# A change to a kernel

A Trainium2 kernel in Tile. Each change is traced through the code before it is run; then its result is given, and at the end why.

## The inputs

From the reference program:

~~~python
D_MODEL = 1024
BATCH = 1
SEQ = 1024
DEPTH = 1
DEC_BATCH = 1
DEC_SEQ = 32
PAST_LEN = 2048
CHUNK = 64
N_MEM = 256
EPS = 1e-6
A_HEADS = 4
A_HEAD_DIM = 128
A_WIDTH = A_HEADS * A_HEAD_DIM
B_WIDTH = D_MODEL
B_BLOCKS = 16
B_BLOCK_DIM = B_WIDTH // B_BLOCKS
CONV_W = 4
LRU_C = 8.0
C_HEADS = 4
C_HEAD_DIM = 128
C_WIDTH = C_HEADS * C_HEAD_DIM
N_BRANCH = 3
IN_COLS = 4 * A_WIDTH + 2 * B_WIDTH + 2 * C_WIDTH + N_BRANCH * D_MODEL
kernel_name = 'hybrid_hgrn2_rglru_memxattn_stream_step'
_drawn_inputs = setup_inputs
def setup_inputs(seed: int = 0) -> dict:
    key = jax.random.key(seed)
    ks = jax.random.split(key, 32)
    f32 = jnp.float32
    def nrm(k, shape, s):
        return jax.random.normal(k, shape, f32) * s
    u = jax.random.uniform(ks[19], (DEPTH, B_WIDTH), f32, 0.9, 0.999)
    sg = u ** (1.0 / LRU_C)
    return {
        'x_prompt': nrm(ks[0], (BATCH, SEQ, D_MODEL), 1.0),
        'x_sample': nrm(ks[1], (DEC_BATCH, DEC_SEQ, D_MODEL), 1.0),
        'mem_prompt': nrm(ks[2], (BATCH, N_MEM, D_MODEL), 1.0),
        'cache_mem_k': nrm(ks[3], (DEPTH, DEC_BATCH, N_MEM, C_HEADS, C_HEAD_DIM), 1.0),
        'cache_mem_v': nrm(ks[4], (DEPTH, DEC_BATCH, N_MEM, C_HEADS, C_HEAD_DIM), 1.0),
        'state_hgrn': nrm(ks[5], (DEPTH, DEC_BATCH, A_HEADS, A_HEAD_DIM, A_HEAD_DIM), 0.5),
        'state_conv': nrm(ks[6], (DEPTH, DEC_BATCH, CONV_W - 1, B_WIDTH), 1.0),
        'state_lru': nrm(ks[7], (DEPTH, DEC_BATCH, B_WIDTH), 0.5),
        'g_mix': 1.0 + nrm(ks[8], (DEPTH, D_MODEL), 0.05),
        'w_in': nrm(ks[9], (DEPTH, D_MODEL, IN_COLS), D_MODEL ** -0.5),
        'lb_logits': nrm(ks[10], (DEPTH + 1, A_WIDTH), 0.1),
        'g_a_out': 1.0 + nrm(ks[11], (DEPTH, A_WIDTH), 0.05),
        'w_a_down': nrm(ks[12], (DEPTH, A_WIDTH, D_MODEL), A_WIDTH ** -0.5),
        'w_conv': nrm(ks[13], (DEPTH, CONV_W, B_WIDTH), CONV_W ** -0.5),
        'b_conv': nrm(ks[14], (DEPTH, B_WIDTH), 0.01),
        'w_lru_r': nrm(ks[15], (DEPTH, B_BLOCKS, B_BLOCK_DIM, B_BLOCK_DIM), B_BLOCK_DIM ** -0.5),
        'b_lru_r': nrm(ks[16], (DEPTH, B_WIDTH), 0.01),
        'w_lru_i': nrm(ks[17], (DEPTH, B_BLOCKS, B_BLOCK_DIM, B_BLOCK_DIM), B_BLOCK_DIM ** -0.5),
        'b_lru_i': nrm(ks[18], (DEPTH, B_WIDTH), 0.01),
        'lru_lambda': jnp.log(sg) - jnp.log1p(-sg),
        'w_b_down': nrm(ks[20], (DEPTH, B_WIDTH, D_MODEL), B_WIDTH ** -0.5),
        'g_mem': 1.0 + nrm(ks[21], (DEPTH, D_MODEL), 0.05),
        'w_mem_k': nrm(ks[22], (DEPTH, D_MODEL, C_WIDTH), D_MODEL ** -0.5),
        'w_mem_v': nrm(ks[23], (DEPTH, D_MODEL, C_WIDTH), D_MODEL ** -0.5),
        'w_c_down': nrm(ks[24], (DEPTH, C_WIDTH, D_MODEL), C_WIDTH ** -0.5),
        'w_out': nrm(ks[25], (DEPTH, D_MODEL, D_MODEL), D_MODEL ** -0.5),
        'g_final': 1.0 + nrm(ks[26], (D_MODEL,), 0.05),
    }
def setup_inputs(seed=0):
    import zlib
    import numpy as np
    out = dict(_drawn_inputs(seed))
    spreads = {}
    factors = {'g_a_out': 3.702, 'b_lru_r': 21.387, 'b_lru_i': 8.0, 'cache_mem_k': 3.472}
    for name, (base, spread) in spreads.items():
        noise = np.random.default_rng([zlib.crc32(name.encode()), seed]).standard_normal(out[name].shape)
        drawn = base * np.exp(spread * noise) if base else spread * noise
        out[name] = jnp.asarray(drawn.astype(out[name].dtype))
    for name, factor in factors.items():
        out[name] = (out[name] * factor).astype(out[name].dtype)
    return out
~~~

## The kernel

This version passes the check below.

~~~python
from contextlib import ExitStack
import concourse.bass as bass
import concourse.tile as tile
from concourse import mybir
from concourse._compat import with_exitstack
F32 = mybir.dt.float32
F32R = mybir.dt.float32r
U32 = mybir.dt.uint32
AF = mybir.ActivationFunctionType
OP = mybir.AluOpType
AX = mybir.AxisListType
PS = bass.MemoryType.PSUM
D = 1024
NSMP = 32
GN = (384, 384, 288)
EPS = 1e-6
V_BCONV, V_BR, V_BI, V_LAM, V_WC, V_SC, V_SL, V_LB, V_GA = 0, 8, 16, 24, 32, 64, 88, 96, 104
NV = 108
C_QA, C_FA, C_VA, C_GA, C_XB, C_GB, C_QC, C_GC, C_ZA, C_ZB, C_ZC = (
    0, 512, 1024, 1536, 2048, 3072, 4096, 4608, 5120, 6144, 7168)
T_BUFS, T2_BUFS = 45, 24
@with_exitstack
def kernel_body(ctx: ExitStack, tc: tile.TileContext, I, O):
    nc = tc.nc
    const = ctx.enter_context(tc.tile_pool(name="const", bufs=1))
    hpool = ctx.enter_context(tc.tile_pool(name="hT", bufs=1))
    wpool = ctx.enter_context(tc.tile_pool(name="w", bufs=2))
    kvp = ctx.enter_context(tc.tile_pool(name="kv", bufs=6))
    small = ctx.enter_context(tc.tile_pool(name="small", bufs=6))
    dense = ctx.enter_context(tc.tile_pool(name="dense", bufs=3, space=PS))
    aux = ctx.enter_context(tc.tile_pool(name="aux", bufs=5, space=PS))
    ctx.enter_context(tc.manual_schedule())
    def copy_r(out, in_):
        nc.scalar.activation(out, in_, AF.Copy)
    def sub_r(out, a, hi, eng=None):
        (eng or nc.vector).tensor_tensor(out, a, hi.bitcast(F32), op=OP.subtract)
    def split(hi, lo, x, eng=None):
        copy_r(hi, x)
        sub_r(lo, x, hi, eng)
    def mms(ps, pairs):
        n = len(pairs)
        out = []
        for i, (ah, al, bh, bl) in enumerate(pairs):
            out.append((ps, ah, bh, i == 0, False))
            out.append((ps, ah, bl, False, False))
            out.append((ps, al, bh, False, i == n - 1))
        return out
    def issue(ms):
        for ps, a, b, st, sp in ms:
            nc.tensor.matmul(ps, a, b, start=st, stop=sp)
    def mm3(ps, pairs):
        issue(mms(ps, pairs))
    def abank(name):
        return aux.tile([128, 512], F32, tag="a", name=name)
    def dbank(name):
        return dense.tile([128, 512], F32, tag="d", name=name)
    slow, fast = [], []
    def advance(lst):
        for g in list(lst):
            try:
                next(g)
            except StopIteration:
                lst.remove(g)
    def start(gen, quick=False):
        (fast if quick else slow).append(gen)
    def slot(ms, after=None):
        if len(ms) > 12:
            h = len(ms) // 2
            issue(ms[:h])
            advance(fast)
            issue(ms[h:])
        else:
            issue(ms)
        advance(fast)
        advance(slow)
        if after is not None:
            after()
    loaded, prepped = {}, {}
    wtiles = []
    def wload(n):
        if n >= len(wtiles) or n in loaded:
            return
        src, r0, kt, c0 = wtiles[n]
        raw = wpool.tile([128, 8, 128], F32, tag="raw", name="wraw")
        nc.sync.dma_start(raw[:, :kt, :], src[r0:r0 + kt * 128, c0:c0 + 128].rearrange("(k p) c -> p k c", p=128))
        loaded[n] = raw
    def wprep(n, eng=None):
        if n >= len(wtiles) or n in prepped:
            return
        wload(n)
        raw = loaded.pop(n)
        kt = wtiles[n][2]
        hi = wpool.tile([128, 8, 128], F32R, tag="hi", name="whi")
        lo = wpool.tile([128, 8, 128], F32R, tag="lo", name="wlo")
        split(hi[:, :kt, :], lo[:, :kt, :], raw[:, :kt, :], eng)
        loaded[n] = None
        prepped[n] = (hi, lo)
        wload(n + 1)
        wload(n + 2)
    wcur = [0]
    def wtile(slots, eng=None):
        n = wcur[0]
        wcur[0] += 1
        wprep(n, eng)
        w = prepped[n]
        for i, (mk, after) in enumerate(slots):
            def then(i=i, after=after):
                if i == 0:
                    wprep(n + 1, eng)
                if after is not None:
                    after()
            slot(mk(w), then)
    ident = const.tile([128, 128], F32, name="ident")
    neghalf = const.tile([128, 1], F32, name="neghalf")
    nc.gpsimd.memset(neghalf, -0.5)
    nc.gpsimd.memset(ident, 1.0)
    nc.gpsimd.affine_select(ident, ident, pattern=[[1, 128]], compare_op=OP.is_equal, fill=0.0,
                            base=0, channel_multiplier=-1)
    def rsqrt(ss, n, scale):
        v = small.tile([128, 1], F32, tag="rsv", name="rsv")
        r = small.tile([128, 1], F32, tag="rsr", name="rsr")
        nc.gpsimd.tensor_scalar(v[:n], ss[:n], scale, EPS, op0=OP.mult, op1=OP.add)
        nc.gpsimd.tensor_tensor(r[:n], v[:n], neghalf[:n], op=OP.pow)
        return r
    w_in = I["w_in"][0]
    for wname in ("w_mem_k", "w_mem_v"):
        for j in range(4):
            wtiles.append((I[wname][0], 0, 8, j * 128))
    def plan_b(i):
        wtiles.append((w_in, 0, 8, C_XB + i * 128))
        wtiles.append((w_in, 0, 8, C_GB + i * 128))
    def plan_down(src, r0, zoff, ahead):
        if zoff is not None:
            for it in range(ahead):
                wtiles.append((w_in, 0, 8, zoff + it * 128))
        for it in range(8):
            if zoff is not None and it + ahead < 8:
                wtiles.append((w_in, 0, 8, zoff + (it + ahead) * 128))
            wtiles.append((src, r0, 4, it * 128))
    AH_B, AH_A, AH_C = 3, 3, 3
    for i in range(5):
        plan_b(i)
    plan_down(I["w_b_down"][0], 0, None, 0)
    for i in range(5, 8):
        plan_b(i)
    plan_down(I["w_b_down"][0], 512, C_ZB, AH_B)
    for j in range(4):
        for c in (C_FA, C_VA, C_QA, C_GA):
            wtiles.append((w_in, 0, 8, c + j * 128))
    plan_down(I["w_a_down"][0], 0, C_ZA, AH_A)
    for j in range(4):
        for c in (C_GC, C_QC):
            wtiles.append((w_in, 0, 8, c + j * 128))
    plan_down(I["w_c_down"][0], 0, C_ZC, AH_C)
    hh = [hpool.tile([128, 8, GN[g]], F32R, name=f"hh{g}") for g in range(3)]
    hl = [hpool.tile([128, 8, GN[g]], F32R, name=f"hl{g}") for g in range(3)]
    kvt = [kvp.tile([128, 3, 128], F32, tag="t", name=f"kvt{i}") for i in range(6)]
    def kv(u):
        return kvt[u // 3][:, u % 3, :]
    VT = const.tile([128, NV], F32, name="VT")
    sneg = const.tile([128, 8], F32, name="sneg")
    spos = const.tile([128, 8], F32, name="spos")
    lb = const.tile([128, 4], F32, name="lb")
    oml = const.tile([128, 4], F32, name="oml")
    def vcol(i):
        return VT[:, i:i + 1]
    with tc.tile_pool(name="ph0", bufs=3, reuse_waits="tile") as ph0:
        def bcast(src, name):
            t = ph0.tile([128, D], F32, tag=name, bufs=1, name=name)
            nc.sync.dma_start(t, bass.AP(tensor=src.tensor, offset=src.offset, ap=[[0, 128], [1, D]]))
            return t
        gts = {}
        xsrc = [I["x_prompt"][0, t * 128:(t + 1) * 128, :] for t in range(8)] + [I["x_sample"][0]]
        jobs = [(I["mem_prompt"][0, t * 128:(t + 1) * 128, :], 128, "gm", hh[2], hl[2], t * 128) for t in range(2)]
        jobs += [(xsrc[t], 128 if t < 8 else NSMP, "gx", hh[t // 3], hl[t // 3], (t % 3) * 128) for t in range(9)]
        xts, hts, rss, pts = {}, {}, {}, {}
        def n_load(s):
            src, n = jobs[s][0], jobs[s][1]
            xts[s] = ph0.tile([128, D], F32, tag="xt", name="xt")
            nc.sync.dma_start(xts[s][:n], src)
        def n_sq(s):
            n = jobs[s][1]
            ht = hts[s] = ph0.tile([128, D], F32, tag="ht", name="ht")
            ss = small.tile([128, 1], F32, tag="ss", name="ss")
            nc.scalar.activation(ht[:n], xts[s][:n], AF.Square, scale=1.0 / 32.0, accum_out=ss[:n])
            rss[s] = rsqrt(ss, n, 1.0)
        def n_mul(s):
            n = jobs[s][1]
            nc.vector.scalar_tensor_tensor(hts[s][:n], xts[s][:n], rss[s][:n], gts[jobs[s][2]][:n],
                                           op0=OP.mult, op1=OP.mult)
        def n_tr(s):
            n = jobs[s][1]
            pts[s] = []
            for q in range(2):
                pt = abank("pt").rearrange("p (k c) -> p k c", c=128)
                for kk in range(4):
                    k = q * 4 + kk
                    nc.tensor.transpose(pt[:, kk, :n], hts[s][:n, k * 128:(k + 1) * 128], ident[:n, :n])
                pts[s].append(pt)
        def n_out(s):
            _, n, _, dh, dl, off = jobs[s]
            for q in range(2):
                pt = pts[s][q]
                a, b = dh[:, q * 4:q * 4 + 4, off:off + n], dl[:, q * 4:q * 4 + 4, off:off + n]
                copy_r(a, pt[:, :, :n])
                sub_r(b, pt[:, :, :n], a)
        warm = ph0.tile([128, 1], F32, bufs=1, name="warm")
        nc.scalar.activation(warm, neghalf, AF.Square)
        n_load(0)
        gts["gm"] = bcast(I["g_mem"], "gm")
        n_load(1)
        wload(0)
        n_load(2)
        gts["gx"] = bcast(I["g_mix"], "gx")
        wload(1)
        nj = len(jobs)
        def norm_step(s):
            if s < nj:
                n_sq(s)
            if 0 <= s - 1 < nj:
                n_mul(s - 1)
                n_tr(s - 1)
            if 2 <= s + 2 < nj and s >= 1:
                n_load(s + 2)
            if 0 <= s - 2 < nj:
                n_out(s - 2)
        vt = ph0.tile([NV, 128], F32, bufs=1, name="vt")
        def load_vecs():
            for r, s in ((V_BCONV, I["b_conv"][0]), (V_BR, I["b_lru_r"][0]), (V_BI, I["b_lru_i"][0]),
                         (V_LAM, I["lru_lambda"][0]), (V_SL, I["state_lru"][0, 0]), (V_GA, I["g_a_out"][0])):
                nc.sync.dma_start(vt[r:r + s.shape[0] // 128, :], s.rearrange("(r c) -> r c", c=128))
            nc.sync.dma_start(vt[V_WC:V_WC + 32, :], I["w_conv"][0].rearrange("j (r c) -> (j r) c", c=128))
            nc.sync.dma_start(vt[V_SC:V_SC + 24, :], I["state_conv"][0, 0].rearrange("j (r c) -> (j r) c", c=128))
            nc.sync.dma_start(vt[V_LB:V_LB + 8, :], I["lb_logits"].rearrange("j (r c) -> (j r) c", c=128))
        def vec_consts():
            pt = abank("ptvec")
            nc.tensor.transpose(pt[:, :NV], vt, ident[:NV, :NV])
            nc.vector.tensor_copy(VT, pt[:, :NV])
            yield
            lam = VT[:, V_LAM:V_LAM + 8]
            ab, e, q, q2, acc, mx = (ph0.tile([128, 8], F32, bufs=1, name=f"tq{i}") for i in range(6))
            l0, l1 = VT[:, V_LB:V_LB + 4], VT[:, V_LB + 4:V_LB + 8]
            t0, t1, m4 = (ph0.tile([128, 4], F32, bufs=1, name=f"tl{i}") for i in range(3))
            nc.vector.tensor_scalar(ab, lam, -1.0, None, op0=OP.mult)
            nc.vector.tensor_scalar(mx, ab, 0.0, None, op0=OP.max)
            nc.vector.tensor_tensor(ab, ab, lam, op=OP.max)
            nc.vector.tensor_tensor(m4, l0, l1, op=OP.max)
            nc.vector.tensor_tensor(t0, l0, m4, op=OP.subtract)
            nc.vector.tensor_tensor(t1, l1, m4, op=OP.subtract)
            yield
            nc.scalar.activation(e, ab, AF.Exp, scale=-1.0)
            nc.scalar.activation(t0, t0, AF.Exp)
            nc.scalar.activation(t1, t1, AF.Exp)
            yield
            nc.vector.tensor_tensor(t1, t0, t1, op=OP.add)
            nc.vector.reciprocal(t1, t1)
            nc.vector.tensor_tensor(lb, t0, t1, op=OP.mult)
            nc.vector.tensor_scalar(oml, lb, -1.0, 1.0, op0=OP.mult, op1=OP.add)
            nc.vector.tensor_scalar(q, e, 2.0, None, op0=OP.add)
            nc.vector.reciprocal(q, q)
            nc.vector.tensor_tensor(q, q, e, op=OP.mult)
            nc.vector.tensor_tensor(q2, q, q, op=OP.mult)
            nc.vector.memset(acc, 1.0 / 15.0)
            for c in (13, 11, 9, 7, 5, 3, 1):
                nc.vector.tensor_tensor(acc, acc, q2, op=OP.mult)
                nc.vector.tensor_scalar(acc, acc, 1.0 / c, None, op0=OP.add)
            nc.vector.tensor_tensor(acc, acc, q, op=OP.mult)
            nc.vector.scalar_tensor_tensor(acc, acc, 2.0, mx, op0=OP.mult, op1=OP.add)
            nc.vector.tensor_scalar(spos, acc, 8.0, None, op0=OP.mult)
            nc.vector.tensor_scalar(sneg, acc, -8.0, None, op0=OP.mult)
        def mem_evac(which, j, ps):
            cm = ph0.tile([128, 2, 128], F32, tag="cm", name="cm")
            nc.scalar.activation(cm, ps[:, :256].rearrange("p (a b) -> p a b", b=128), AF.Copy)
            yield
            pt = abank("ptm").rearrange("p (k c) -> p k c", c=128)
            for h in range(2):
                nc.tensor.transpose(pt[:, h, :], cm[:, h, :], ident)
            om = ph0.tile([128, 2, 128], F32, tag="om", name="om")
            nc.vector.tensor_copy(om, pt[:, 0:2, :])
            for h in range(2):
                nc.gpsimd.tensor_copy(kv(j * 4 + which * 2 + h), (cm if which == 0 else om)[:, h, :])
            yield
            nc.sync.dma_start(O[5 + which][0, 0, :, j, :].rearrange("(a p) d -> p a d", p=128), om)
        for s in range(4):
            norm_step(s)
        wprep(0)
        load_vecs()
        def feed():
            for s in range(4, 10):
                norm_step(s)
                yield
        start(feed())
        for n in range(8):
            which, j = divmod(n, 4)
            ps = dbank("psmem")
            def mk(w, ps=ps):
                return mms(ps[:, :256], [(w[0][:, k, :], w[1][:, k, :], hh[2][:, k, :256], hl[2][:, k, :256])
                                         for k in range(8)])
            if n == 3:
                start(vec_consts())
            wtile([(mk, lambda which=which, j=j, ps=ps: start(mem_evac(which, j, ps)))],
                  nc.gpsimd if n % 2 else None)
        pre = {}
        w = prepped[wcur[0]]
        for g in range(2):
            ps = pre[g] = dbank("psxb")[:, :GN[g]]
            mm3(ps, [(w[0][:, k, :], w[1][:, k, :], hh[g][:, k, :], hl[g][:, k, :]) for k in range(8)])
            if g == 0:
                norm_step(10)
                advance(slow)
        norm_step(11)
        norm_step(12)
        while slow:
            advance(slow)
    tp = ctx.enter_context(tc.tile_pool(name="t", bufs=1, reuse_waits="tile"))
    phase = ExitStack()
    def next_phase(name, bufs):
        phase.close()
        return phase.enter_context(tc.tile_pool(name=name, bufs=bufs, reuse_waits="tile"))
    def T(g, name, dt=F32):
        if g < 2:
            return tp.tile([128, 384], dt, tag="t", bufs=T_BUFS, name=name)
        return tp.tile([128, 288], dt, tag="t2", bufs=T2_BUFS, name=name)
    def inproj_slots(name, out, after=None):
        r = []
        for g in range(3):
            def mk(w, g=g):
                if g in pre:
                    out[name, g] = pre.pop(g)
                    return []
                ps = dbank(name)[:, :GN[g]]
                out[name, g] = ps
                return mms(ps, [(w[0][:, k, :], w[1][:, k, :], hh[g][:, k, :], hl[g][:, k, :]) for k in range(8)])
            r.append((mk, (lambda g=g: after(g)) if after else None))
        return r
    def prod_split(x, g):
        ph, pl = T(g, "ph", F32R), T(g, "pl", F32R)
        split(ph, pl, x)
        return ph, pl
    bp = next_phase("bp", 1)
    ST = const.tile([128, 64], F32, name="ST")
    stv = ST.rearrange("p (r i) -> p i r", i=8)
    scv = VT[:, V_SC:V_SC + 24].rearrange("p (j r) -> p r j", r=8)
    graw = [bp.tile([128, 128], F32, name=f"graw{i}") for i in range(2)]
    for t in graw:
        nc.gpsimd.memset(t, 0.0)
    def gate_load(i):
        if i < 8:
            for t, nm in ((0, "w_lru_r"), (1, "w_lru_i")):
                for b in range(2):
                    s = slice(b * 64, b * 64 + 64)
                    nc.sync.dma_start(graw[t][s, s], I[nm][0, 2 * i + b])
    gate_load(0)
    merged = [[None] * 3 for _ in range(8)]
    prods_b = {}
    def branch_b(i):
        R = {}
        xc, xh, xl, pr, pi, r, ig, th, sg, gw = {}, {}, {}, {}, {}, {}, {}, {}, {}, []
        prev = [None]
        def evac_x(g):
            ps, npr = R["psxb", g], (384 if g < 2 else 256)
            xbp = bp.tile([128, 388], F32, tag="xbp", bufs=2, name="xbp")
            xc[g] = T(g, "xc")
            nc.scalar.activation(xc[g], ps, AF.Identity, scale=vcol(V_WC + 24 + i), bias=vcol(V_BCONV + i))
            nc.scalar.activation(xbp[:, 3:3 + npr], ps[:, :npr], AF.Copy)
            if g == 0:
                nc.gpsimd.memset(xbp[:, 0:3], 0.0)
            else:
                nc.gpsimd.tensor_copy(xbp[:, 0:3], prev[0][:, 384:387])
            segs = [(0, 0, npr)]
            if g == 2:
                nc.scalar.activation(xbp[:, 262:294], ps[:, 256:288], AF.Copy)
                nc.gpsimd.tensor_copy(xbp[:, 259:262], scv[:, i, :])
                segs.append((259, 256, 32))
                nc.gpsimd.tensor_copy(stv[:, i, 0:3], xbp[:, 256:259])
                nc.gpsimd.tensor_copy(stv[:, i, 4:7], xbp[:, 291:294])
            prev[0] = xbp
            for j in range(3):
                for si, so, sn in segs:
                    nc.vector.scalar_tensor_tensor(xc[g][:, so:so + sn], xbp[:, si + j:si + j + sn],
                                                   vcol(V_WC + j * 8 + i), xc[g][:, so:so + sn],
                                                   op0=OP.mult, op1=OP.add)
        def splitx(g):
            xh[g], xl[g] = T(g, "xh", F32R), T(g, "xl", F32R)
            split(xh[g], xl[g], xc[g])
        def gates(g):
            n = GN[g]
            pr[g], pi[g] = abank("pr")[:, :n], abank("pi")[:, :n]
            mm3(pr[g], [(gw[0][0], gw[0][1], xh[g], xl[g])])
            mm3(pi[g], [(gw[1][0], gw[1][1], xh[g], xl[g])])
        def sigs(g):
            r[g], ig[g], th[g] = T(g, "r"), T(g, "ig"), T(g, "th")
            nc.scalar.activation(r[g], pr[g], AF.Sigmoid, bias=vcol(V_BR + i))
            nc.scalar.activation(ig[g], pi[g], AF.Sigmoid, bias=vcol(V_BI + i))
            nc.scalar.activation(th[g], r[g], AF.Tanh, scale=spos[:, i:i + 1])
            nc.gpsimd.tensor_tensor(ig[g], ig[g], xc[g], op=OP.mult)
        def evac_g(g):
            sg[g] = T(g, "sgb")
            nc.scalar.activation(sg[g], R["psgb", g], AF.Sigmoid)
            nc.vector.tensor_tensor(sg[g], sg[g], R["psgb", g], op=OP.mult)
        def chain():
            for t in range(2):
                gh = bp.tile([128, 128], F32R, tag=f"gh{t}", name="gh")
                gl = bp.tile([128, 128], F32R, tag=f"gl{t}", name="gl")
                split(gh, gl, graw[t])
                gw.append((gh, gl))
            gate_load(i + 1)
            evac_x(0)
            yield
            splitx(0)
            evac_x(1)
            yield
            gates(0)
            splitx(1)
            evac_x(2)
            yield
            sigs(0)
            gates(1)
            splitx(2)
            evac_g(0)
            yield
            sigs(1)
            gates(2)
            evac_g(1)
            yield
            sigs(2)
            evac_g(2)
            yield
            for g in range(3):
                nc.scalar.activation(r[g], r[g], AF.Exp, scale=sneg[:, i:i + 1])
                nc.gpsimd.tensor_tensor(xc[g], r[g], r[g], op=OP.mult)
                nc.vector.scalar_tensor_tensor(th[g], xc[g], 1.0, th[g], op0=OP.add, op1=OP.mult)
            yield
            hprev = 0.0
            for g in range(3):
                nc.scalar.activation(th[g], th[g], AF.Sqrt)
                if g == 0:
                    nc.gpsimd.memset(th[g][:, 0:1], 1.0)
                nc.vector.tensor_tensor(ig[g], ig[g], th[g], op=OP.mult)
                hs, a, u, npr = xc[g], r[g], ig[g], (384 if g < 2 else 256)
                nc.vector.tensor_tensor_scan(hs[:, :npr], a[:, :npr], u[:, :npr], hprev, op0=OP.mult, op1=OP.add)
                hprev = hs[:, npr - 1:npr]
                if g == 2:
                    nc.vector.tensor_tensor_scan(hs[:, 256:288], a[:, 256:288], u[:, 256:288], vcol(V_SL + i),
                                                 op0=OP.mult, op1=OP.add)
                    nc.gpsimd.tensor_copy(ST[:, 24 + i:25 + i], hs[:, 255:256])
                    nc.gpsimd.tensor_copy(ST[:, 56 + i:57 + i], hs[:, 287:288])
            yield
            out = []
            for g in range(3):
                nc.vector.tensor_tensor(sg[g], sg[g], xc[g], op=OP.mult)
                out.append(prod_split(sg[g], g))
            prods_b[i] = out
        wtile(inproj_slots("psxb", R, lambda g: start_now(chain()) if g == 0 else None))
        wtile(inproj_slots("psgb", R))
    def start_now(gen):
        next(gen)
        start(gen)
    nlo = [0]
    def down(prods, zoff, mode, ahead, fp=None):
        zs = {}
        def ztile(it):
            R = {}
            zs[it] = {}
            def after(g):
                s = zs[it][g] = T(g, "sz")
                nc.scalar.activation(s, R["psz", g], AF.Sigmoid)
            wtile(inproj_slots("psz", R, after))
        def evac(it, g, ps):
            if mode == "first":
                m = merged[it][g] = T(g, "m")
                nc.scalar.activation(m, ps, AF.Copy)
                return
            m, z = merged[it][g], zs[it][g]
            if mode == "second":
                nc.vector.tensor_tensor(m, m, ps, op=OP.add)
                nc.gpsimd.tensor_tensor(m, m, z, op=OP.mult)
                return
            nc.vector.tensor_tensor(z, z, ps, op=OP.mult)
            if mode == "mid":
                nc.gpsimd.tensor_tensor(m, m, z, op=OP.add)
                return
            nc.vector.tensor_tensor(m, m, z, op=OP.add)
            ph = T(g, "mhi", F32R)
            if nlo[0] < 12 and not (g < 2 and it % 2):
                pl = (kvp if nlo[0] % 2 else fp).tile([128, 384], F32R, tag="t", name="mlo")[:, :GN[g]]
                nlo[0] += 1
            else:
                pl = T(g, "mlo", F32R)
            split(ph, pl, m)
            merged[it][g] = (ph, pl)
        if zoff is not None:
            for it in range(ahead):
                ztile(it)
        if fp is not None:
            assert not slow and not fast, (slow, fast)
            fp = fp()
        for it in range(8):
            if zoff is not None and it + ahead < 8:
                ztile(it + ahead)
            if mode == "last" and it + ahead == 8:
                start(wout_prep())
            slots = []
            for g in range(3):
                box = {}
                def mk(w, g=g, box=box):
                    ps = box["ps"] = dbank("psdn")[:, :GN[g]]
                    return mms(ps, [(w[0][:, k, :], w[1][:, k, :], prods[k][g][0], prods[k][g][1]) for k in range(4)])
                slots.append((mk, lambda it=it, g=g, box=box: evac(it, g, box["ps"])))
            wtile(slots)
    for i in range(5):
        branch_b(i)
    down([prods_b[i] for i in range(4)], None, "first", 0)
    for i in range(5, 8):
        branch_b(i)
    so = const.tile([64, 128], F32, name="so")
    def state_out():
        for _ in range(5):
            yield
        pt = abank("ptst")
        nc.tensor.transpose(pt[:64, :128], ST, ident)
        nc.vector.tensor_copy(so, pt[:64, :128])
        yield
        for r0, nr, dst in ((0, 24, O[3][0, 0].rearrange("j (r c) -> (j r) c", c=128)),
                            (24, 8, O[4][0, 0].rearrange("(r c) -> r c", c=128)),
                            (32, 24, O[8][0, 0].rearrange("j (r c) -> (j r) c", c=128)),
                            (56, 8, O[9][0, 0].rearrange("(r c) -> r c", c=128))):
            nc.sync.dma_start(dst, so[r0:r0 + nr, :])
    start(state_out())
    class Lazy:
        def __init__(self, f):
            self.f = f
        def __getitem__(self, k):
            return self.f(k)
    down(Lazy(lambda k: prods_b[4 + k]), C_ZB, "second", AH_B)
    ap = next_phase("ap", 2)
    bd = ap.tile([128, 128], F32, bufs=1, name="bd")
    nc.gpsimd.memset(bd, 1.0)
    nc.gpsimd.affine_select(bd, bd, pattern=[[1, 128]], compare_op=OP.is_ge, fill=0.0,
                            base=0, channel_multiplier=-1)
    nc.gpsimd.memset(bd[0:64, 64:128], 0.0)
    attm = [ap.tile([128, 128], F32, bufs=1, name=f"attm{i}") for i in range(2)]
    for t in attm:
        nc.gpsimd.memset(t, 0.0)
    rm = ap.tile([128, 384], F32, bufs=1, name="rm")
    nc.gpsimd.memset(rm, 1.0)
    nc.gpsimd.memset(rm.rearrange("p (c t) -> p c t", t=64)[:, :, 0:1], 0.0)
    natt = [0]
    prods_a = {}
    def branch_a(j):
        R = {}
        f, lf, b, eb, kg, kd, va, qg, sg, el = {}, {}, {}, {}, {}, {}, {}, {}, {}, {}
        vs = ap.tile([32, 128], F32, tag="vs", name="vs")
        S0 = ap.tile([128, 128], F32, tag="S0", bufs=1, name="S0")
        def c64(t, g):
            nf = 6 if g < 2 else 4
            return t[:, :nf * 64].rearrange("p (c t) -> p c t", t=64), nf
        def ev_va(g):
            vT = T(g, "vT")
            nc.scalar.activation(vT, R["psva", g], AF.Copy)
            va[g] = vT
        def tr_va(g):
            n, vT = GN[g], va[g]
            pt = abank("ptv")
            for c in range(0, n, 128):
                m = min(128, n - c)
                nc.tensor.transpose(pt[:m, c:c + 128], vT[:, c:c + m], ident)
            v = va[g] = T(g, "v")
            w = min(n, 384) if g < 2 else 256
            nc.vector.tensor_copy(v[:, :w], pt[:, :w])
            if g == 2:
                nc.vector.tensor_copy(vs, pt[:32, 256:384])
        def ev_qa(g):
            q = qg[g] = T(g, "q")
            nc.scalar.activation(q, R["psqa", g], AF.Sigmoid)
            nc.vector.tensor_tensor(q, q, R["psqa", g], op=OP.mult)
            nc.vector.tensor_tensor(q, q, eb[g], op=OP.mult)
        def ev_ga(g):
            s = sg[g] = T(g, "sga")
            nc.scalar.activation(s, R["psga", g], AF.Sigmoid)
            nc.vector.tensor_tensor(s, s, R["psga", g], op=OP.mult)
        def chain():
            nc.sync.dma_start(S0, I["state_hgrn"][0, 0, j])
            for g in range(3):
                f[g] = T(g, "f")
                nc.scalar.activation(f[g], R["psfa", g], AF.Sigmoid)
                nc.vector.tensor_scalar(f[g], f[g], oml[:, j:j + 1], lb[:, j:j + 1], op0=OP.mult, op1=OP.add)
                if g < 2:
                    yield
            yield
            for g in range(3):
                lf[g], b[g] = T(g, "lf"), T(g, "b")
                nc.scalar.activation(lf[g], f[g], AF.Ln)
                nc.vector.tensor_tensor_scan(b[g], rm[:, :GN[g]], lf[g], 0.0, op0=OP.mult, op1=OP.add)
                nc.gpsimd.tensor_scalar(f[g], f[g], -1.0, 1.0, op0=OP.mult, op1=OP.add)
            ev_va(0)
            yield
            for g in range(3):
                eb[g], kg[g] = T(g, "eb"), T(g, "kg")
                nc.scalar.activation(eb[g], b[g], AF.Exp)
                nc.scalar.activation(kg[g], b[g], AF.Exp, scale=-1.0)
                bv, nf = c64(b[g], g)
                lv, _ = c64(lf[g], g)
                nc.vector.tensor_tensor(lv, bv[:, :, 63:64].to_broadcast([128, nf, 64]), bv, op=OP.subtract)
                if g == 2:
                    nc.vector.tensor_scalar(lf[g][:, 256:288], b[g][:, 256:288], -1.0, b[g][:, 287:288],
                                            op0=OP.mult, op1=OP.add)
            tr_va(0)
            ev_va(1)
            yield
            for g in range(3):
                kd[g] = lf[g]
                nc.scalar.activation(kd[g], lf[g], AF.Exp)
                ev, nf = c64(eb[g], g)
                el[g] = small.tile([128, 8], F32, tag="el", bufs=6, name="el")
                nc.gpsimd.tensor_copy(el[g][:, :nf], ev[:, :, 63])
                if g == 2:
                    nc.gpsimd.tensor_copy(el[g][:, 4:5], eb[g][:, 287:288])
                nc.vector.tensor_tensor(kg[g], kg[g], f[g], op=OP.mult)
                nc.gpsimd.tensor_tensor(kd[g], kd[g], f[g], op=OP.mult)
            tr_va(1)
            ev_va(2)
            yield
            tr_va(2)
            ev_qa(0)
            yield
            start(hgrn(), True)
            ev_qa(1)
            yield
            ev_qa(2)
            yield
            for g in range(3):
                ev_ga(g)
                yield
        def hgrn():
            qg2, kd2, elp, on = {}, {}, {}, {}
            def prep(g):
                npair = 3 if g < 2 else 2
                w = npair * 128
                qg2[g], kd2[g] = T(g, "qg2"), T(g, "kd2")
                v4 = lambda t: t[:, :w].rearrange("p (c h t) -> p c h t", h=2, t=64)
                eh = el[g][:, :2 * npair].rearrange("p (c h) -> p c h", h=2)
                bc = lambda h: eh[:, :, h:h + 1].to_broadcast([128, npair, 64])
                nc.gpsimd.tensor_scalar(v4(kd2[g])[:, :, 1, :], v4(kd[g])[:, :, 1, :], 1.0, 0.0, op0=OP.mult, op1=OP.add)
                nc.gpsimd.tensor_tensor(v4(kd2[g])[:, :, 0, :], v4(kd[g])[:, :, 0, :], bc(1), op=OP.mult)
                nc.gpsimd.tensor_scalar(v4(qg2[g])[:, :, 0, :], v4(qg[g])[:, :, 0, :], 1.0, 0.0, op0=OP.mult, op1=OP.add)
                nc.gpsimd.tensor_tensor(v4(qg2[g])[:, :, 1, :], v4(qg[g])[:, :, 1, :], bc(0), op=OP.mult)
                elp[g] = small.tile([128, 4], F32, tag="elp", name="elp")
                nc.gpsimd.tensor_tensor(elp[g][:, :npair], eh[:, :, 0], eh[:, :, 1], op=OP.mult)
            units = [(g, c) for g in range(3) for c in range(3)]
            nu = len(units)
            pu, po, at, kt, rs, Ss = {}, {}, {}, {}, {}, {-1: None}
            def geo(u):
                g, c = units[u]
                smp = g == 2 and c == 2
                return g, c, smp, (32 if smp else 128), slice(c * 128, c * 128 + (32 if smp else 128))
            def u0(u):
                g, c, smp, m, sl = geo(u)
                p = pu[u] = abank("pu")
                nc.tensor.matmul(p[:m, 0:m], kg[g][:, sl], qg[g][:, sl], start=True, stop=True)
                if not smp:
                    c0 = c * 128
                    nc.tensor.matmul(p[0:64, 128:192], kd[g][:, c0:c0 + 64], qg[g][:, c0 + 64:c0 + 128],
                                     start=True, stop=True)
                nc.tensor.transpose(p[:m, 192:320], kd[g][:, sl] if smp else kd2[g][:, sl], ident)
            def u1(u):
                g, c, smp, m, sl = geo(u)
                a = at[u] = attm[u % 2]
                nc.vector.copy_predicated(a[:m, :m], bd[:m, :m].bitcast(U32), pu[u][:m, 0:m])
                if not smp:
                    nc.vector.tensor_copy(a[0:64, 64:128], pu[u][0:64, 128:192])
                kt[u] = ap.tile([128, 128], F32, tag="kt", name="kt")
                nc.scalar.activation(kt[u][:m], pu[u][:m, 192:320], AF.Copy)
            def u2(u):
                g, c, smp, m, sl = geo(u)
                vv = vs if smp else va[g][:, sl]
                S = S0 if smp else Ss[u - 1]
                po[u] = abank("po")
                nc.tensor.matmul(pu[u][:, 320:448], kt[u][:m], vv, start=True, stop=True)
                nc.tensor.matmul(po[u][:m, 0:128], at[u][:m, :m], vv, start=True, stop=(S is None))
                if S is not None:
                    nc.tensor.matmul(po[u][:m, 0:128], qg[g][:, sl] if smp else qg2[g][:, sl], S,
                                     start=False, stop=True)
            def u3(u):
                g, c, smp, m, sl = geo(u)
                S = S0 if smp else Ss[u - 1]
                Sn = Ss[u] = ap.tile([128, 128], F32, tag="S", bufs=3, name="S")
                if S is None:
                    nc.vector.tensor_copy(Sn, pu[u][:, 320:448])
                else:
                    dec = el[g][:, 4:5] if smp else elp[g][:, c:c + 1]
                    nc.vector.scalar_tensor_tensor(Sn, S, dec, pu[u][:, 320:448], op0=OP.mult, op1=OP.add)
                if smp:
                    nc.sync.dma_start(O[7][0, 0, j], Sn)
                elif u == 7:
                    nc.sync.dma_start(O[2][0, 0, j], Sn)
                sq = ap.tile([128, 128], F32, tag="sq", bufs=1, name="sq")
                ss = small.tile([128, 1], F32, tag="ss", name="ss")
                nc.scalar.activation(sq[:m], po[u][:m, 0:128], AF.Square, accum_out=ss[:m])
                rs[u] = rsqrt(ss, m, 1.0 / 128.0)
            def u4(u):
                g, c, smp, m, sl = geo(u)
                if c == 0:
                    on[g] = T(0, "on")
                nc.vector.tensor_scalar(on[g][:m, c * 128:c * 128 + 128], po[u][:m, 0:128], rs[u][:m], None, op0=OP.mult)
            def fin(g):
                n = GN[g]
                pot = abank("pot")
                for c in range(3):
                    m = 32 if (g == 2 and c == 2) else 128
                    nc.tensor.transpose(pot[:, c * 128:c * 128 + m], on[g][:m, c * 128:c * 128 + 128], ident[:m, :m])
                s = sg[g]
                nc.vector.scalar_tensor_tensor(s, pot[:, :n], vcol(V_GA + j), s, op0=OP.mult, op1=OP.mult)
                prods_a[j][g] = prod_split(s, g)
            prods_a[j] = {}
            prep(0)
            yield
            yield
            for t in range(nu + 4):
                if t < nu:
                    u0(t)
                if 0 <= t - 1 < nu:
                    u2(t - 1)
                if 0 <= t - 2 < nu:
                    u4(t - 2)
                if 0 <= t - 1 < nu:
                    u3(t - 1)
                if t < nu:
                    u1(t)
                if t in (1, 3):
                    prep((t + 1) // 2)
                if t >= 5 and (t - 5) % 3 == 0:
                    fin((t - 5) // 3)
                yield
        wtile(inproj_slots("psfa", R, lambda g: start_now(chain()) if g == 0 else None))
        wtile(inproj_slots("psva", R))
        wtile(inproj_slots("psqa", R))
        wtile(inproj_slots("psga", R))
    for j in range(4):
        branch_a(j)
    down(Lazy(lambda k: prods_a[k]), C_ZA, "mid", AH_A)
    scl = 128.0 ** -0.5
    cp = next_phase("cp", 1)
    prods_c = {}
    def branch_c(j):
        R, q, sg, W = {}, {}, {}, {}
        def ev_gc(g):
            s = sg[g] = T(g, "sgc")
            nc.scalar.activation(s, R["psgc", g], AF.Tanh, scale=0.5)
            nc.vector.scalar_tensor_tensor(s, s, 1.0, R["psgc", g], op0=OP.add, op1=OP.mult)
        def ev_qc(g):
            q[g] = (T(g, "qh", F32R), T(g, "ql", F32R))
            split(q[g][0], q[g][1], R["psqc", g])
            if g == 2:
                W["qs"] = cp.tile([128, 32], F32, tag="qsm", name="qsm")
                nc.vector.tensor_copy(W["qs"], R["psqc", 2][:, 256:288])
        def kvsplit(w):
            h = cp.tile([128, 2, 128], F32R, tag=f"m{w}h", name="mh")
            l = cp.tile([128, 2, 128], F32R, tag=f"m{w}l", name="ml")
            for u in range(2):
                split(h[:, u], l[:, u], kv(j * 4 + w * 2 + u))
            W[w] = (h.rearrange("p a d -> p (a d)"), l.rearrange("p a d -> p (a d)"))
        def chain():
            W["ck"] = cp.tile([128, 2, 128], F32, tag="ck", name="ck")
            nc.sync.dma_start(W["ck"], I["cache_mem_k"][0, 0, :, j, :].rearrange("(a p) d -> p a d", p=128))
            for g in range(3):
                ev_gc(g)
                if g == 2:
                    kvsplit(0)
                yield
            ptc = abank("ptc")
            for a in range(2):
                nc.tensor.transpose(ptc[:, a * 128:(a + 1) * 128], W["ck"][:, a, :], ident)
            ev_qc(0)
            W["ckt"] = cp.tile([128, 256], F32, tag="ckt", name="ckt")
            nc.vector.tensor_copy(W["ckt"], ptc[:, :256])
            yield
            start(attn())
            ev_qc(1)
            yield
            W["cv"] = cp.tile([128, 2, 128], F32, tag="cv", name="cv")
            nc.sync.dma_start(W["cv"], I["cache_mem_v"][0, 0, :, j, :].rearrange("(a p) d -> p a d", p=128))
            kvsplit(1)
            ev_qc(2)
            yield
        def attn():
            prods_c[j] = {}
            ex, prt, po = {}, {}, {}
            def units(g):
                return [(c * 128, 128) for c in range(3 if g < 2 else 2)] + ([(256, 32)] if g == 2 else [])
            def scores(g):
                pa, pb = abank("pssa"), abank("pssb")
                reg = [pa[:, 0:256], pa[:, 256:512], pb[:, 0:256]]
                for i, (c0, m) in enumerate(units(g)):
                    ps = reg[i]
                    if m == 128:
                        mm3(ps, [(q[g][0][:, c0:c0 + 128], q[g][1][:, c0:c0 + 128], W[0][0], W[0][1])])
                    else:
                        nc.tensor.matmul(ps[:m], W["qs"], W["ckt"], start=True, stop=True)
                for i, (c0, m) in enumerate(units(g)):
                    mx = small.tile([128, 1], F32, tag="mx", name="mx")
                    nc.vector.reduce_max(mx[:m], reg[i][:m], axis=AX.X)
                    nb = small.tile([128, 1], F32, tag="nb", name="nb")
                    nc.gpsimd.tensor_scalar(nb[:m], mx[:m], -scl, None, op0=OP.mult)
                    ex[g, i] = cp.tile([128, 256], F32, tag="ex", bufs=3, name="ex")
                    sm = small.tile([128, 1], F32, tag="sm", name="sm")
                    nc.scalar.activation(ex[g, i][:m], reg[i][:m], AF.Exp, scale=scl, bias=nb[:m], accum_out=sm[:m])
                    ex[g, i, "s"] = sm
            def scale_(g):
                for i, (c0, m) in enumerate(units(g)):
                    ri = small.tile([128, 1], F32, tag="ri", name="ri")
                    nc.vector.reciprocal(ri[:m], ex[g, i, "s"][:m])
                    nc.vector.tensor_scalar(ex[g, i][:m], ex[g, i][:m], ri[:m], None, op0=OP.mult)
            def trans(g):
                npr = 384 if g < 2 else 256
                prt[g] = []
                for a in range(2):
                    pt = abank("ptp")
                    for i, (c0, m) in enumerate(units(g)):
                        nc.tensor.transpose(pt[:, c0:c0 + m], ex[g, i][:m, a * 128:(a + 1) * 128], ident[:m, :m])
                    h_, l_ = T(g, "prh", F32R), T(g, "prl", F32R)
                    split(h_[:, :npr], l_[:, :npr], pt[:, :npr])
                    if g == 2:
                        W["pr", a] = cp.tile([128, 32], F32, tag=f"prs{a}", name="prs")
                        nc.vector.tensor_copy(W["pr", a], pt[:, 256:288])
                    prt[g].append((h_[:, :npr], l_[:, :npr]))
            def pv(g):
                npr = 384 if g < 2 else 256
                po[g] = abank("poc")
                mm3(po[g][:, :npr], [(W[1][0][:, a * 128:a * 128 + 128], W[1][1][:, a * 128:a * 128 + 128],
                                      prt[g][a][0], prt[g][a][1]) for a in range(2)])
                if g == 2:
                    for a in range(2):
                        nc.tensor.matmul(po[g][:, 256:288], W["cv"][:, a, :], W["pr", a], start=(a == 0), stop=(a == 1))
                s = sg[g]
                nc.vector.scalar_tensor_tensor(s, s, 0.5, po[g][:, :GN[g]], op0=OP.mult, op1=OP.mult)
                prods_c[j][g] = prod_split(s, g)
            scores(0)
            yield
            scale_(0)
            trans(0)
            yield
            pv(0)
            scores(1)
            yield
            scale_(1)
            trans(1)
            yield
            pv(1)
            scores(2)
            yield
            scale_(2)
            trans(2)
            yield
            pv(2)
        wtile(inproj_slots("psgc", R, lambda g: start_now(chain()) if g == 0 else None))
        wtile(inproj_slots("psqc", R))
    for j in range(4):
        branch_c(j)
    wo_at = [(c // 3, (c % 3) * 128) if c < 6 else (2, (c - 6) * 128) for c in range(8)]
    xs = [I["x_prompt"][0, t * 128:(t + 1) * 128, :] for t in range(8)] + [I["x_sample"][0]]
    os_ = [O[0][0, t * 128:(t + 1) * 128, :] for t in range(8)] + [O[1][0]]
    xf = {}
    G = {}
    def wout_prep():
        raws = {}
        def ld(c):
            if c < 8:
                raws[c] = wpool.tile([128, 8, 128], F32, tag="raw", name="wraw")
                nc.sync.dma_start(raws[c], I["w_out"][0, :, c * 128:(c + 1) * 128].rearrange("(k p) c -> p k c", p=128))
        ld(0)
        ld(1)
        yield
        for c in range(8):
            g, o = wo_at[c]
            split(hh[g][:, :, o:o + 128], hl[g][:, :, o:o + 128], raws[c])
            ld(c + 2)
            yield
    def xload(t):
        if t < 9:
            n = 128 if t < 8 else NSMP
            xf[t] = wpool.tile([128, D], F32, tag="raw", name="xf")
            nc.sync.dma_start(xf[t][:n], xs[t])
    down(Lazy(lambda k: prods_c[k]), C_ZC, "last", AH_C, lambda: next_phase("fp", 6))
    while slow or fast:
        advance(fast)
        advance(slow)
    gf = wpool.tile([128, D], F32, tag="hi", name="gf")
    s_ = I["g_final"]
    nc.sync.dma_start(gf, bass.AP(tensor=s_.tensor, offset=s_.offset, ap=[[0, 128], [1, D]]))
    xload(0)
    xload(1)
    nsp = ((0, 0, 384), (1, 384, 384), (2, 768, 256))
    for t in range(9):
        n = 128 if t < 8 else NSMP
        g, o = t // 3, (t % 3) * 128
        x = xf[t]
        y = wpool.tile([128, D], F32, tag="lo", name="yf")
        s3 = small.tile([128, 3], F32, tag="s3", name="s3")
        for gi, c0, cn in nsp:
            ps = dbank("psout")
            ms = mms(ps[:n, :cn], [(merged[k][g][0][:, o:o + n], merged[k][g][1][:, o:o + n],
                                    hh[gi][:, k, :cn], hl[gi][:, k, :cn]) for k in range(8)])
            def after(ps=ps, c0=c0, cn=cn, gi=gi, n=n, x=x, y=y, s3=s3):
                nc.vector.tensor_tensor(x[:n, c0:c0 + cn], x[:n, c0:c0 + cn], ps[:n, :cn], op=OP.add)
                nc.scalar.activation(y[:n, c0:c0 + cn], x[:n, c0:c0 + cn], AF.Square, scale=1.0 / 32.0,
                                     accum_out=s3[:n, gi:gi + 1])
            slot(ms, after)
        def fin(t=t, n=n, x=x, y=y, s3=s3):
            ss = small.tile([128, 1], F32, tag="ss", name="ss")
            nc.gpsimd.tensor_tensor(ss[:n], s3[:n, 0:1], s3[:n, 1:2], op=OP.add)
            nc.gpsimd.tensor_tensor(ss[:n], ss[:n], s3[:n, 2:3], op=OP.add)
            rs = rsqrt(ss, n, 1.0)
            nc.vector.scalar_tensor_tensor(y[:n], x[:n], rs[:n], gf[:n], op0=OP.mult, op1=OP.mult)
            nc.sync.dma_start(os_[t], y[:n])
            xload(t + 2)
        fin()
    phase.close()
_INS = ['x_prompt', 'x_sample', 'mem_prompt', 'cache_mem_k', 'cache_mem_v', 'state_hgrn', 'state_conv', 'state_lru',
        'g_mix', 'w_in', 'lb_logits', 'g_a_out', 'w_a_down', 'w_conv', 'b_conv', 'w_lru_r', 'b_lru_r', 'w_lru_i',
        'b_lru_i', 'lru_lambda', 'w_b_down', 'g_mem', 'w_mem_k', 'w_mem_v', 'w_c_down', 'w_out', 'g_final']
_OUTS = [(1, 1024, 1024), (1, 32, 1024), (1, 1, 4, 128, 128), (1, 1, 3, 1024), (1, 1, 1024), (1, 1, 256, 4, 128),
         (1, 1, 256, 4, 128), (1, 1, 4, 128, 128), (1, 1, 3, 1024), (1, 1, 1024)]
def kernel(**inputs):
    import numpy as _np
    import concourse.bacc as _bacc
    from concourse.bass_utils import run_bass_kernel_spmd as _run
    nc = _bacc.Bacc("TRN2", target_bir_lowering=False, num_devices=1)
    arrays, ins = {}, {}
    for name in _INS:
        a = _np.ascontiguousarray(inputs[name])
        arrays[f"in_{name}"] = a
        ins[name] = nc.dram_tensor(f"in_{name}", a.shape, mybir.dt.from_np(a.dtype), kind="ExternalInput").ap()
    outs = [nc.dram_tensor(f"out_{i}", s, F32, kind="ExternalOutput").ap() for i, s in enumerate(_OUTS)]
    with tile.TileContext(nc) as tc:
        kernel_body(tc, ins, outs)
    r = _run(nc, [arrays], core_ids=[0])
    return tuple(r.results[0][f"out_{i}"] for i in range(len(_OUTS)))
~~~

## The check

Each version is built for the chip and then run in the instruction-level simulator with its race detector on. The run must end, and the outputs must be finite and agree with the reference within bounds. A version can fail by a data race, a semaphore race, a deadlock, NaN or inf, wrong values, a read of memory that it has not written, or a refusal by the build. The simulator fills memory that was never written with NaN and refuses most reads of bytes that still belong to an earlier tile. Tile gives a tile its slot at its first write; tiles of one tag take their slots in the order in which the code first writes them, while other ready work may be reordered; a deadlock over slots is found when the kernel is built.

## Change 1, to the kernel above

~~~diff
--- before.py
+++ after.py
@@ -55,6 +55,7 @@
     def dbank(name):
         return dense.tile([128, 512], F32, tag="d", name=name)
     slow, fast = [], []
+    par = [0]
     def advance(lst):
         for g in list(lst):
             try:
@@ -72,7 +73,9 @@
         else:
             issue(ms)
         advance(fast)
-        advance(slow)
+        par[0] = (par[0] + 1) % 2 if len(ms) == 12 else 0
+        if par[0] == 0:
+            advance(slow)
         if after is not None:
             after()
     loaded, prepped = {}, {}
@@ -410,21 +413,21 @@
             splitx(0)
             evac_x(1)
             yield
-            gates(0)
             splitx(1)
             evac_x(2)
             yield
-            sigs(0)
-            gates(1)
+            gates(0)
             splitx(2)
             evac_g(0)
-            yield
+            sigs(0)
+            yield
+            gates(1)
+            evac_g(1)
             sigs(1)
+            yield
             gates(2)
-            evac_g(1)
-            yield
+            evac_g(2)
             sigs(2)
-            evac_g(2)
             yield
             for g in range(3):
                 nc.scalar.activation(r[g], r[g], AF.Exp, scale=sneg[:, i:i + 1])
@@ -480,7 +483,7 @@
             if mode == "mid":
                 nc.gpsimd.tensor_tensor(m, m, z, op=OP.add)
                 return
-            nc.vector.tensor_tensor(m, m, z, op=OP.add)
+            nc.gpsimd.tensor_tensor(m, m, z, op=OP.add)
             ph = T(g, "mhi", F32R)
             if nlo[0] < 12 and not (g < 2 and it % 2):
                 pl = (kvp if nlo[0] % 2 else fp).tile([128, 384], F32R, tag="t", name="mlo")[:, :GN[g]]
@@ -499,7 +502,7 @@
             if zoff is not None and it + ahead < 8:
                 ztile(it + ahead)
             if mode == "last" and it + ahead == 8:
-                start(wout_prep())
+                start(wout_prep(), True)
             slots = []
             for g in range(3):
                 box = {}
@@ -835,24 +838,16 @@
                 s = sg[g]
                 nc.vector.scalar_tensor_tensor(s, s, 0.5, po[g][:, :GN[g]], op0=OP.mult, op1=OP.mult)
                 prods_c[j][g] = prod_split(s, g)
-            scores(0)
-            yield
-            scale_(0)
-            trans(0)
-            yield
-            pv(0)
-            scores(1)
-            yield
-            scale_(1)
-            trans(1)
-            yield
-            pv(1)
-            scores(2)
-            yield
-            scale_(2)
-            trans(2)
-            yield
-            pv(2)
+            for t in range(8):
+                if t in (2, 4, 6):
+                    trans(t // 2 - 1)
+                if t in (3, 5, 7):
+                    pv(t // 2 - 1)
+                if t in (0, 2, 4):
+                    scores(t // 2)
+                    scale_(t // 2)
+                if t < 7:
+                    yield
         wtile(inproj_slots("psgc", R, lambda g: start_now(chain()) if g == 0 else None))
         wtile(inproj_slots("psqc", R))
     for j in range(4):
@@ -873,7 +868,7 @@
         yield
         for c in range(8):
             g, o = wo_at[c]
-            split(hh[g][:, :, o:o + 128], hl[g][:, :, o:o + 128], raws[c])
+            split(hh[g][:, :, o:o + 128], hl[g][:, :, o:o + 128], raws[c], nc.gpsimd if c % 2 else None)
             ld(c + 2)
             yield
     def xload(t):
~~~

### Trace

1. The diff in order:
 - `par` gates `advance(slow)`. A 12-matmul slot advances `slow` only every second time; any other length resets `par` and advances.
 - `branch_b.chain`: `gates`/`sigs`/`evac_g` move. They touch `xh`/`xl` (tags `t`, `t2`), PSUM `pr`/`pi` (tag `a`) and `psgb`.
 - `evac`, last mode: the merge add moves to GpSimd.
 - `wout_prep` joins `fast`.
 - `attn`: 7 segments become 8. It touches `ex` (3 bufs), `pssa`/`pssb`/`ptp`/`poc`, `m0*`/`m1*` and `cv` (1 buf each).
 - `wout_prep`: odd-`c` subtract goes to GpSimd.

2. `par`. In-projection slots have 8*3 = 24 matmuls and `pre` slots have 0, so both advance. Down slots have 4*3 = 12. In the first down (24 slots) `par` runs 1,0,1,0, giving 12 advances. Does any consumer need work now delayed? At that point `slow` holds chain(4) with three segments left, run at slots 1, 3 and 5. The down reads only `prods_b[0..3]`, and chain(3) finished at slot `psxb`2 of branch 4. Chain(4) is finished long before the second down. Chain(7) and `state_out` run during the nine 24-matmul `ztile` slots: chain(7) needs 3 advances, and `state_out` transposes `ST` at its sixth, after chain(7) writes it at its second. `hgrn` is in `fast`, which is not gated. Nothing is starved.

3. T slots during the stretched first down. Tag `t`: 16 for prods 0..3, 10 for chain(4) (`xc,r,ig,th,sg`), about 4 `m`, and 4 new products: 34 of 45. It fits.

4. `branch_b` reorder. Still nine segments. With slots `psxb`0,1,2 and `psgb`0,1,2:
 - seg1: `evac_x(0)`
 - seg2: `splitx(0)`, `evac_x(1)`
 - seg3: `splitx(1)`, `evac_x(2)`
 - seg4, at `psgb`0: `gates(0)`, `splitx(2)`, `evac_g(0)`, `sigs(0)`
 - seg5: group 1
 - seg6: group 2.

 Each `evac_g(g)` runs in the advance right after its `psgb` matmuls are issued. Each `gates(g)` follows its `splitx(g)`, and each `sigs(g)` follows its `gates(g)`. `pr`/`pi` are read in the segment that writes them, so fewer aux banks stay live. `gh`/`gl` (1 buf) are rewritten by chain(i+1) seg1, after seg6's last `gates(2)`. Two groups of `xh`/`xl` now overlap. Peak `t` for i=7 is at seg2: 16 `m` + 8 products + 10 of chain(6) + 2 `xc` + 2 split = 38; at seg4 it is about 37. Below 45.

5. Merge add. `nc.gpsimd.tensor_tensor(m, m, z, op=OP.add)`: `z` is already the SBUF result of `nc.vector.tensor_tensor(z, z, ps, ...)`, and `m` is a T tile. The Trainium skill on PSUM bars GpSimd from PSUM, and no operand lies there. Tile orders the engines; the split after it reads `m`.

6. `wout_prep` in `fast`. It starts at it=5, after `ztile(7)` at it=4, so no in-projection reads `hh`/`hl` afterwards. A 12-matmul slot runs `advance(fast)` once, so one step per slot at the same place before `after` as before. The `raw` order against `wload` is unchanged; had it stayed in `slow` it would have halved. Leftovers drain in `while slow or fast`. The odd-`c` GpSimd subtract has SBUF operands only, of the same kind as `wprep(…, nc.gpsimd)`.

7. `attn` by hand: t0 scores0, scale0; t1 nothing; t2 trans0, scores1, scale1; t3 pv0; t4 trans1, scores2, scale2; t5 pv1; t6 trans2; t7 pv2. `start(attn())` falls in the advance at `psqc`1, and `list(lst)` is a copy, so t0 runs at `psqc`2 of branch j, t1..t6 at the six slots of branch j+1, and t7 at `psgc`0 of j+2 (or the first `ztile` slot). The old pv2 ran at `psqc`2 of j+1.
 `ex`: `trans(g)` precedes `scores(g+1)` in each segment. At `psqc`2 attn(j) t6 precedes attn(j+1) t0 in the list. Three buffers suffice.

8. Suspicion: chain(j+1) runs `kvsplit(1)` and the `cv` load at `psqc`2 of j+1, now before pv2(j), which reads the old `m1h`/`m1l`/`cv` in their one slot. Is there a cycle? ScalarE stops at the `m1h` write until TensorE does pv2(j). What TensorE issues before that:
 - trans2(j): needs `ex` scaled at t4, earlier.
 - scores0(j+1): needs `q[0]` (`psqc`0) and `m0*` (`psgc`2), both earlier.
 - `psgc`0(j+2): weights prepared at `psqc`0 of j+1; its dense bank is that of `psqc`0, freed by `ev_qc(0)`.
 - pv2(j): `prt[2]` and `prs` from t6, which stands before chain(j+1) in the list.

9. Aux banks over that stretch, in order: p1, p1', a2, b2, ptc, poc1, p2, p2', a0', b0', poc2. With five slots, p2 takes p1', p2' takes a2, a0' takes b2, b0' takes ptc, and poc2 takes poc1. Their readers are the t4 splits, `reduce_max` and exps, the `ckt` copy, and pv1's VectorE multiply at `psqc`1, all ahead of `kvsplit(1)`. So TensorE reaches pv2(j) without needing anything behind the stalled write, and the stall ends. The sync queue waiting at `cv` holds only later loads; the needed weights are already loaded.

10. Same question for `kvsplit(0)` at `psgc`2 of j+1 against scores2(j) at `psqc`0. The old segment 5 stood there too. TensorE now does trans1 first, which needs `ex[1]` scaled at t2; p1/p1' and a2/b2 take banks read at t2. No operand comes from behind `kvsplit(0)`.

11. The assert `not slow and not fast`: attn(3) runs t1..t7 at `ztile` slots 0..6 of 9 and ends at t7 without a yield. Chain(3) ends at slot 0. The lists are empty.
 Tag `t2` at t7 of attn(3): 8 `m` + 6 products + 2 `z` + 1 `sgc` + 4 prt + 2 = 23 of 24. It is tight but fits, and prt is freed once pv2's matmuls finish. Tag `t` stays near 38 over these `ztile` slots.

12. Values: the same operations on the same operands, with the add and subtract on another engine. No finding remains. The riskiest new access is `kvsplit(1)` overwriting `m1h` with pv2 of the previous head still to come; it is closed by t6's `split(h_[:, :npr], ...)` standing ahead of it, so pv2 waits on nothing behind it. The forecast is a pass, with a slot deadlock as the residual risk.

Verdict before the run: it passes the check (chance of passing: 84 in 100).

### Result

The version passed the check.

## Why change 1 passed

A near version deadlocked:

~~~text
DeadlockException: Deadlock detected!
Tile wraw_11272 (needed by I-11273, InstDMACopy from kernel.py::865) is waiting for a slot of tag 'raw' of pool 'w' (bufs=2); all of that tag's slots are held by wraw_11182, wraw_11249.
If the tiles on a line above must be live at the same time, raise bufs= for their tag or give some of them another tag.
  line 930, in kernel: with tile.TileContext(nc) as tc:
~~~

From that version to this one:

~~~diff
--- before.py
+++ after.py
@@ -141,5 +141,5 @@
                 wtiles.append((w_in, 0, 8, zoff + (it + ahead) * 128))
             wtiles.append((src, r0, 4, it * 128))
-    AH_B, AH_A, AH_C = 3, 3, 4
+    AH_B, AH_A, AH_C = 3, 3, 3
     for i in range(5):
         plan_b(i)
~~~

Weight tiles d6, d7 below are the last two, and `raw` has two slots. The narrowest place is `wout_prep`, whose `ld` shares tag `raw` with `wload`. With `AH_C` 3 it starts at it=5. At d5's first slot d6 and d7 are already loaded, so no `wload` remains. `ld(0)` and `ld(1)` queue; `then` runs `wprep(d6)`, freeing one slot. The `w_out` tiles cycle through that slot, each load waiting only for a split issued before its own, until `wprep(d7)` frees the other.

With `AH_C` 4 it starts at it=4. `ld(0)` and `ld(1)` are issued, then `wprep(d5)` calls `wload` for d7, ahead of `ld(2)`. Once chunks 0 and 1 are split, d6 and d7 hold both slots. The third chunk's `split` is issued at d5's first slot, before `then` reaches `wprep(d6)`. ScalarE waits for `ld(2)`, which waits for a release standing behind it in ScalarE's stream.

The message bears this out. Its line 865 is the `nc.sync.dma_start(raws[c], ...)` inside `ld` (the last hunk of change 1 puts the `yield` after `ld(1)` at line 868, and the two versions have the same line numbers), so a `w_out` load waits while two `wraw` tiles hold `raw`. It names no weights; that the holders are d6 and d7 and the waiting load is `ld(2)` follows from the order in which the code issues them.

The rule is from the code and the message: under `tc.manual_schedule()`, a load must not need a slot whose releasing split is issued behind the load's own consumer on the same engine. `AH_B, AH_A, AH_C = 3, 3, 3` with `it + ahead == 8` keeps it.

The trace in hindsight. The forecast was right. One count is off: step 4 puts the peak of tag `t` for i=7 at seg2 with 38, but by seg6 the 16 `m`, 12 products and chain(7)'s own 10 tiles already make 38, and the first `sz` of the second down makes 39. That is still below 45, so the verdict is untouched; Steps 7 to 11 did the deciding work on `attn`; their bank, `ex` and slot counts hold on recount, including 23 of 24 for `t2`. Step 6 reached the real narrow place but closed it on "The raw order against `wload` is unchanged", which is true but leans on the earlier version's pass and does not show why the order is free of a cycle. It did not list which weights hold the two `raw` slots at d5's first slot, so its stated riskiest access, `kvsplit(1)`, is not the one the near run exposed. The pass settles the build-time slot doubts for `m1h`, `m0h`, `cv`, `t2` and `raw`; it settles nothing about a chip.

To carry over. When, under `tc.manual_schedule()`, a side generator draws from the same two-buffer tag as a weight prefetcher, list the tiles holding both slots at its first step and check that every later load waits only for a split issued before its own consumer; starting it one weight tile earlier is enough to close a cycle.
